# A change to a kernel

A Trainium2 kernel in raw Bass. Each change is traced through the code before it is run; then its result is given, and at the end why.

## The inputs

From the reference program:

~~~python
D_MODEL = 1024
BATCH = 1
SEQ = 256
DEPTH = 2
N_MIXERS = 2
RET_QK_DIM = 256
RET_HEADS = D_MODEL // RET_QK_DIM
RET_V_DIM = 2 * RET_QK_DIM
RET_QK = RET_HEADS * RET_QK_DIM
RET_V = RET_HEADS * RET_V_DIM
RET_CHUNK = 128
ROPE_BASE = 10000.0
DILATED_PAIRS = ((128, 1), (512, 4), (2048, 16))
ATT_GROUPS = 3
ATT_HEAD_DIM = 64
ATT_HEADS = D_MODEL // ATT_HEAD_DIM
ATT_GROUP_W = ATT_HEADS * ATT_HEAD_DIM
BAND_BLOCK = 128
NUM_BUCKETS = 32
MAX_DISTANCE = 2048
D_FF = ((8 * D_MODEL + 3 * 256 - 1) // (3 * 256)) * 256
DEEPNORM_ALPHA = (2 * DEPTH) ** 0.25
DEEPNORM_BETA = (8 * DEPTH) ** -0.25
LN_EPS = 1e-5
GN_EPS = 1e-5
D_MIX = D_MODEL
ATT_HEADS_2 = 8
ATT_HD = 64
D_ATT = ATT_HEADS_2 * ATT_HD
D_CONV = 256
CONV_GROUPS = 4
CONV_K = 31
D_RNN = 256
RNN_BLOCKS = 4
RNN_BD = D_RNN // RNN_BLOCKS
RNN_CONV_K = 4
RG_C = 8.0
Q_BLOCK = 128
EPS = 1e-6
Q0, Q1 = 0, D_ATT
K0, K1 = Q1, Q1 + D_ATT
V0, V1 = K1, K1 + D_ATT
F0, F1 = V1, V1 + ATT_HEADS_2
R0, R1 = C1, C1 + D_RNN
def setup_inputs(seed=0):
    out = dict(first_inputs(seed))
    for name, value in second_inputs(seed + 1).items():
        if name != "x":
            out[name + "_2"] = value
    return out
def setup_inputs(seed=0):
    import zlib
    import numpy as np
    out = dict(_drawn_inputs(seed))
    spreads = {}
    factors = {'rel_bias': 2.99,
     'norm1_g_2': 4.299,
     'conv_dw_b_2': 11.632,
     'conv_ln_g_2': 42.876,
     'conv_ln_b_2': 44.051,
     'rg_conv_b_2': 2.8,
     'rg_b_r_2': 24.07,
     'rg_b_i_2': 8.0,
     'norm2_g_2': 29.693,
     'final_g_2': 35.296}
    for name, (base, spread) in spreads.items():
        noise = np.random.default_rng([zlib.crc32(name.encode()), seed]).standard_normal(out[name].shape)
        drawn = base * np.exp(spread * noise) if base else spread * noise
        out[name] = __import__('jax').numpy.asarray(drawn.astype(out[name].dtype))
    for name, factor in factors.items():
        out[name] = (out[name] * factor).astype(out[name].dtype)
    return out
~~~

## The kernel

This version passes the check below. Parts that the changes do not touch are left out, as marked.

~~~python
from contextlib import ExitStack
import numpy as np
import concourse.bass as bass
from concourse import mybir
F32 = mybir.dt.float32
F32R = mybir.dt.float32r
U32 = mybir.dt.uint32
ACT = mybir.ActivationFunctionType
ALU = mybir.AluOpType
AX = mybir.AxisListType.X
P = 128
T = 256
D = 1024
DB = D // P
TILE = 1024
NC_T = T // P
RH, RQ, RV = 4, 256, 512
RVB = RH * RV // P
FF = 2816
FU = FF // P // 2
G3, AH, HD = 3, 16, 64
# ... lines 22 to 25 left out
H2 = 8
# ... lines 27 to 29 left out
RG_C = 8.0
PICK_STEPS = 47
FULL_ROWS, SHORT = 3, 4
CANDS = 16 * FULL_ROWS + SHORT * (16 - FULL_ROWS)
MASKED = -1e30
LOWEST = -3.0e38
RET0 = 0
RET_V, RET_QK, RET_G, RET_O = 16, 16, 32, 48
FFN_TILES = 6 * FU
ATT_TILES = 80
B2_TILES = 21 + 8 + 16 + 128 + 128
U_PICK, U_FREE = 56, 62
U_STEPS, U_LATE = 64, 66
START = {"ret": 0, "ffn0": 64, "att": 64 + FFN_TILES, "ffn1": 64 + FFN_TILES + ATT_TILES}
# ... lines 44 to 46 left out
EV = {"ret": 0, "ffn0": 32, "att": 32 + 4 * FU, "ffn1": 32 + 4 * FU + 48}
EV["b0"] = EV["ffn1"] + 4 * FU
EV["b1"] = EV["b0"] + 161
B_FIRST, B_VALUES, B_REST = [0, 5, 6, 1, 3, 2, 4], 17, [9, 13, 10, 14, 11, 15, 12, 16, 7, 8]
# ... lines 51 to 62 left out
def build(nc, stream, x_in, consts, ret_c, att_c, vecs, rg_w, keys, scratch, out):
    with ExitStack() as ctx:
        def sb(name, cols, dt=F32):
            return ctx.enter_context(nc.sbuf_tensor(name, [P, *cols], dt))
        def sem(name):
            return ctx.enter_context(nc.semaphore(name))
# ... lines 69 to 76 left out
        wh = [sb(f"wh{i}", [DB, P], F32R) for i in range(4)]
        mh, ml = sb("mh", [4, T], F32R), sb("ml", [4, T], F32R)
        cst = sb("cst", [NCONST])
# ... lines 80 to 86 stand in the diff
        ps = ctx.enter_context(nc.psum_tensor("ps", [P, 8, 512], F32))
        ps_a, ps_t, ps_x = ps[:, 0:4, :], ps[:, 4:6, :], ps[:, 6:8, :]
        acc = ps_a.rearrange("p a (b t) -> p (a b) t", b=2)
        def ar(off, *shape):
            n = int(np.prod(shape))
            v = arena[:, off:off + n]
            if len(shape) == 2:
                v = v.rearrange("p (a b) -> p a b", a=shape[0])
            elif len(shape) == 3:
                v = v.rearrange("p (a b c) -> p a b c", a=shape[0], b=shape[1])
            elif len(shape) == 4:
                v = v.rearrange("p (a b c d) -> p a b c d", a=shape[0], b=shape[1], c=shape[2])
            return v
        ident, ones = cst[:, C_ID:C_ID + P], cst[:, C_ONE:C_ONE + P]
# ... lines 101 to 103 left out
        ln_rows = ar(3072, 2, D)
# ... lines 105 to 110 left out
        norm_rows = nc.dram_tensor("norm_rows", (104, P), F32, kind="Internal").ap()
# ... lines 112 to 114 left out
        sd, rsq = ar(29696, 2, 384), ar(30720, 4, T)
        rstat = ar(10880, 2, 2, T)
        fg, fu, fm = ar(8192, 2, 512), ar(9216, 2, 512), ar(10240, 2, 512)
# ... lines 118 to 124 stand in the diff
            "p (g j) -> p g j", g=G3) for s in range(2)] for n in range(2)]
# ... lines 126 to 130 left out
        ast = ar(2048, 2, 8)
        q2, k2, v2 = ar(8192, 4, T), ar(9216, 4, T), ar(10240, NC_T, 512)
        fz = ar(11264, 6, T)
        ca, cg = ar(12800, 2, T), ar(13312, 2, T)
# ... lines 135 to 147 stand in the diff
            n = int(np.prod(shape))
            names = " ".join("abcd"[:len(shape)])
            return picks[:, off:off + n].rearrange(f"p ({names}) -> p {names}",
# ... lines 151 to 169 left out
        w_hi, w_lo, mm_done, evac = sem("w_hi"), sem("w_lo"), sem("mm_done"), sem("evac")
# ... lines 171 to 174 left out
        dve_step, act_step = sem("dve_step"), sem("act_step")
        n_acc0, n_half, n_row, n_mu, n_zc, n_std, n_by, n_turned, n_hi, n_lo, n_up = (
            sem(f"norm_{s}") for s in "first_chunk second_chunk_half residual mean centred std diagonal turned "
            "hi lo updated".split())
        rows_in_vec, rows_copied, rows_stored, ln_in = (
            sem(f"norm_rows_{s}") for s in "turned copied stored loaded".split())
        rope_mm, rope_done = sem("rope_mm"), sem("rope_done")
        r_s, r_sd, r_y, r_yg, r_sq, r_var, r_std, r_out = (
            sem(f"ret_{s}") for s in "scores decayed y gated squares var std out".split())
        f_mid = sem("ffn_mid")
        silu_done, q_scaled = sem("silu_of_sums_done"), sem("att_queries_scaled")
        b_vec, b_vecc, b_store = sem("bias_vec"), sem("bias_vec_copied"), sem("bias_stored")
        b_in = [sem(f"bias_in{n}") for n in range(4)]
        a_shared, a_s1 = sem("att_scores_bank_shared"), sem("att_scores1")
        a_s, a_b, a_m1, a_m, a_e, a_p, a_t, a_tc, a_o, a_oc, a_hi, a_lo = (
            sem(f"att_{s}") for s in "scores biased max1 max exp probs turned turned_copied out out_copied hi lo".split())
        z_done, cum_done = sem("forget_z"), sem("forget_cum")
# ... lines 192 to 204 stand in the diff
        g_put, g_late = sem("peer_gates_put"), sem("peer_late_weighted")
        o_ready, o_stored = sem("out_ready"), sem("out_stored")
        block = ctx.enter_context(nc.Block())
        NORMS = [("ln", "acc", V_LNG, V_LNB), ("ln", "acc", V_LNG + 8, V_LNB + 8),
# ... lines 209 to 213 left out
        ln_before = [sum(m == "ln" for m, *_ in NORMS[:k]) for k in range(10)]
# ... lines 215 to 221 left out
        def _(sp):
# ... lines 223 to 225 left out
            def rows_behind(b):
# ... lines 227 to 233 left out
                if h == 0 and g == 0:
                    sp.wait_ge(b_store, 16)
# ... lines 236 to 242 stand in the diff
                    sp.wait_ge(mm_done, b - 3)
# ... lines 244 to 285 left out
            for n, (c, a, z) in enumerate(OUT_PIECES):
                sp.wait_ge(o_ready, n + 1)
                sp.dma_start(out[c * P:(c + 1) * P, a:z], o_rows[:, c, a:z]).then_inc(o_stored, 16)
            sp.wait_ge(o_stored, 16 * len(OUT_PIECES))
        @block.gpsimd
        def _(pool):
            pool.dma_start(xr[:, :, :], x_in.rearrange("(c p) d -> p c d", p=P)).then_inc(x_in_s, 16)
# ... lines 293 to 322 stand in the diff
        def _(act):
            A = nc.scalar.activation
            steps = [0]
            def link(ins):
                steps[0] = steps[0] + 1
                ins.then_inc(act_step, 1)
                act.wait_ge(act_step, steps[0])
            def hi(b, i=None, body=0):
                if i is None and b >= TILES:
                    return
                n = 0 if i is None else i
                act.wait_ge(raw_ready[b % 4], 16 * (b // 4 + 1) + n * (4 * body))
                if b >= 4:
                    act.wait_ge(mm_done, (b - 3) + n * body)
                A(wh[b % 4][:, :, :], raw[:, b % 4, :].rearrange("p (a b) -> p a b", a=DB), ACT.Copy) \
                    .then_inc(w_hi, 1)
# ... lines 339 to 356 left out
            def silu_of_sum(e, n, dst, i=None, body=0):
                act.wait_ge(evac, e + 1 + (0 if i is None else i * body))
                A(dst, sums[:, n % 2, :], ACT.Silu).then_inc(silu_done, 1)
# ... lines 360 to 375 left out
            def norm(k, nxt=None, before=0, after=0):
                kind, source, gain, bias = NORMS[k]
                eps = vec[:, V_EPS1:V_EPS1 + 1] if kind == "ln" else vec[:, V_EPS2:V_EPS2 + 1]
                for n in range(before):
                    hi(nxt + n)
                A(unused, ones[:, 0:1], ACT.Sqrt)
                for c in range(NC_T):
                    if kind == "ln":
                        act.wait_ge(n_mu, 2 * ln_before[k] + c + 1)
                        link(A(squares, xr[:, c, :], ACT.Square, accum_out=nst[:, c, 2:3], bias=nst[:, c, 1:2]))
                    elif source is None:
                        act.wait_ge(n_up, 2 * ln_before[k - 1] + c + 1)
                        link(A(squares, xr[:, c, :], ACT.Square, accum_out=nst[:, c, 2:3]))
                    elif c == 0:
                        act.wait_ge(n_row, row_before[k] + 1)
                        link(A(squares, xr[:, c, :], ACT.Square, accum_out=nst[:, c, 2:3]))
                    else:
                        act.wait_ge(n_row, row_before[k] + 2)
                        link(A(squares[:, 0:512], xr_halves[:, 1, 0, :], ACT.Square, accum_out=nst[:, 1, 5:6]))
                        link(A(nst[:, 1, 6:7], nst[:, 1, 5:6], ACT.Identity, bias=eps, scale=1.0 / D))
                        act.wait_ge(n_row, row_before[k] + 3)
                        link(A(squares[:, 512:D], xr_halves[:, 1, 1, :], ACT.Square, accum_out=nst[:, 1, 2:3]))
                        eps = nst[:, 1, 6:7]
                    A(nst[:, c, 3:4], nst[:, c, 2:3], ACT.Sqrt, bias=eps, scale=1.0 / D).then_inc(n_std, 1)
                    if c == 0 and k == 4:
                        hi(nxt + 1)
                for n in range(before, before + after):
                    hi(nxt + n)
                if k in (3, 8):
                    return
                for b in range(DB):
                    act.wait_ge(n_turned, split_before[k] + b + 1)
                    if kind == "ln":
                        A(xh[:, b, :], zT[b], ACT.Identity, bias=vec[:, bias + b:bias + b + 1]).then_inc(n_hi, 1)
                    else:
                        A(xh[:, b, :], zT[b], ACT.Copy, scale=vec[:, gain + b:gain + b + 1]).then_inc(n_hi, 1)
# ... lines 412 to 463 left out
            def ffn(k):
                name = f"ffn{k}"
                g0, e0, u0 = START[name], EV[name], PAIR[name]
                def a_tiles(g, e, u, i=None):
                    for j in range(4):
                        hi(g + j + 2, i, 12)
                        if j < 2:
                            silu_of_sum(e + j, j, fg[:, u % 2, j * T:(j + 1) * T], i, 8)
                def pair(u, tile, i=None):
# ... lines 473 to 479 stand in the diff
                    for v in range(2):
                        b = g0 + 4 + 6 * v
                        a_tiles(b, e0 + 4 + 4 * v, v + 1, i)
                        hi(b + 4 + 2, i, 12)
                        pair(v + 1, b, i)
                        hi(b + 5 + 2, i, 12)
            ffn(0)
            norm(1, START["att"], 1, 1)
# ... lines 488 to 494 stand in the diff
                      sums[:, i // 2 % 2, :].rearrange("p (c t) -> p c t", c=NC_T)[:, :, ::-1],
                      ACT.Copy, scale=HD ** -0.5).then_inc(q_scaled, 1)
            for i in range(6):
                att_tile(0, i)
                if i == 3:
                    act.wait_ge(b_vec, 1)
                    for g in range(G3):
                        A(bv[0:AH, g, :], ps_a[0:AH, g, 0:384], ACT.Copy).then_inc(b_vecc, 1)
            values(g0 + 6, 4, 24, av)
            def exps1(h):
                act.wait_ge(a_m1, h + 1)
                A(probs_at[h % 4][:, 0:768], probs_at[h % 4][:, 0:768], ACT.Exp, bias=ast[:, h % 2, 2:3],
                  accum_out=ast[:, h % 2, 4:5]).then_inc(act_step, 1)
                steps[0] += 1
            def exps0(h):
                act.wait_ge(a_m, h + 1)
                A(probs_at[h % 4][:, 768:1152], probs_at[h % 4][:, 768:1152], ACT.Exp, bias=ast[:, h % 2, 3:4],
                  accum_out=ast[:, h % 2, 5:6]).then_inc(a_e, 1)
            def turned(h):
                dst = turned_at[h % 2]
# ... lines 515 to 567 left out
            for k in range(2):
# ... lines 569 to 576 left out
                n0 = AH + H2 * k
                def exps2(h):
                    s = h % 2
# ... lines 580 to 589 stand in the diff
                    A(p2T[h % 2], ps_x[:, 0, 0:384], ACT.Copy).then_inc(a_tc, 1)
                def out2(j):
                    act.wait_ge(a_o, n0 + 2 * j + 2)
                    A(o2[:, j, :], ps_x[:, 1, 0:T], ACT.Copy).then_inc(a_oc, 2)
                def heads_hi(j):
                    act.wait_ge(a_oc, n0 + 2 * j + 2)
                    A((mh[:, 1 + j, :] if j < 3 else xh[:, 3, :]), o2[:, j, :], ACT.Copy).then_inc(a_hi, 1)
                for p in range(27):
                    hi(g0 + p + 2)
                    if p < 7 or 11 <= p < 21:
                        dst, func, kw = dsts[B_FIRST[p] if p < 7 else B_REST[p - 11]]
                        evacuate(g0 + p, e0 + (p if p < 7 else p - 4), dst, func, **kw)
                    j = (p - 13) // 2
                    if p == 1:
# ... lines 604 to 607 left out
                        A(fz[0:H2, 3, :], fz[0:H2, 2, :], ACT.Ln, bias=ones[0:H2, 0:1]).then_inc(z_ln, 1)
                    elif p == 5:
                        act.wait_ge(rg_mm, k + 1)
                        for b in range(2):
                            c = 2 * k + b
                            A(rr[:, b, :], ps_a[:, 0, b * T:(b + 1) * T], ACT.Sigmoid,
                              bias=vec[:, V_BR + c:V_BR + c + 1]).then_inc(rg_sig, 1)
# ... lines 615 to 623 stand in the diff
                    elif 13 <= p < 23 and p % 2:
                        if p == 13:
                            act.wait_ge(rg_m2, k + 1)
                            A(mu, mu, ACT.Sqrt).then_inc(rg_mult, 1)
# ... lines 628 to 742 left out
        def _(dve):
            V = nc.vector
            steps = [0]
            def link(ins, wait=True):
                steps[0] = steps[0] + 1
                ins.then_inc(dve_step, 1)
                if wait:
                    dve.wait_ge(dve_step, steps[0])
            def lo(b, i=None, body=0):
                if i is None and b >= TILES:
                    return
                n = 0 if i is None else i
                dve.wait_ge(w_hi, b + 1 + n * body)
                V.tensor_tensor(wl[b % 4][:, :, :], raw[:, b % 4, :].rearrange("p (a b) -> p a b", a=DB),
                                wh[b % 4][:, :, :].bitcast(F32), ALU.subtract).then_inc(w_lo, 1)
# ... lines 758 to 773 left out
            def norm(k, nxt=None, before=0, after=0, first_sum=None):
                kind, source, gain, bias = NORMS[k]
                ln, split = kind == "ln", k not in (3, 8)
# ... lines 777 to 785 left out
                def row1():
                    dve.wait_ge(mm_done, acc_tiles(k))
                    residual(k, 1, (1,))
                    if ln:
                        dve.wait_ge(n_row, row_before[k] + 3)
                        V.tensor_scalar(nst[:, 1, 1:2], nst[:, 1, 0:1], nst[:, 1, 5:6], -1.0 / D,
                                        ALU.add, ALU.mult).then_inc(n_mu, 1)
                def centred(c):
                    if c == 0:
                        dve.wait_ge(ln_in, 16 * (ln_before[k] + 1))
                    dve.wait_ge(n_mu, 2 * ln_before[k] + c + 1)
                    V.scalar_tensor_tensor(out=zc[:, c, :], in0=xr[:, c, :], scalar=nst[:, c, 1:2],
                                           in1=ln_rows[:, 0, :], op0=ALU.add, op1=ALU.mult).then_inc(n_zc, 1)
                def scaled(c):
                    dve.wait_ge(n_std, 2 * k + c + 1)
                    link(V.reciprocal(nst[:, c, 4:5], nst[:, c, 3:4]))
                    if split:
                        V.tensor_scalar(by_rstd[:, c, :], ident, nst[:, c, 4:5], None, ALU.mult).then_inc(n_by, 1)
                def updated(c):
                    V.scalar_tensor_tensor(out=xr[:, c, :], in0=zc[:, c, :], scalar=nst[:, c, 4:5],
                                           in1=ln_rows[:, 1, :], op0=ALU.mult, op1=ALU.add).then_inc(n_up, 1)
# ... lines 807 to 815 left out
                else:
# ... lines 817 to 819 left out
                    row1_half()
                    if not ln:
                        scaled(0)
                    if k == 8:
                        dve.wait_ge(ln_in, 16 * 5)
                        out_piece(*OUT_PIECES[0])
                    row1()
                    if ln:
                        scaled(0)
# ... lines 829 to 851 left out
                            .then_inc(n_lo, 1)
# ... lines 853 to 863 stand in the diff
            dve.wait_ge(vec_in, 16)
            V.tensor_tensor(head_rows[:, :], ident[:, 0:H2], ident[:, 32:32 + H2], ALU.add).then_inc(rows_in, 1)
            lam = vec[:, V_LAM:V_LAM + 4]
            link(V.tensor_scalar(spw[:, 0, :], lam, -1.0, None, ALU.mult))
            V.tensor_tensor(spw[:, 1, :], spw[:, 0, :], lam, ALU.max).then_inc(sp_abs, 1)
# ... lines 869 to 878 left out
            for n in range(17, 0, -2):
                link(V.tensor_tensor(spw[:, 5, :], spw[:, 5, :], spw[:, 4, :], ALU.mult))
# ... lines 881 to 888 stand in the diff
                    if m % 4 == 3:
                        n = m // 4
                        dve.wait_ge(mm_done, g0 + m + 1)
# ... lines 892 to 937 left out
            for n in range(16):
# ... lines 939 to 961 left out
                elif n == 12:
                    ret_gate(2)
# ... lines 964 to 970 stand in the diff
            dve.wait_ge(silu_done, 16)
# ... lines 972 to 980 left out
            def a_sums(k, g, e, u, j, i=None):
                n = 0 if i is None else i
                if j < 2:
                    dve.wait_ge(silu_done, 16 + 2 * FU * k + 2 * u + n * 4)
# ... lines 985 to 991 stand in the diff
                silus = 16 + 2 * FU * k
                def mid(u, e, i=None):
                    n = 0 if i is None else i
                    dve.wait_ge(evac, e + n * 8)
                    dve.wait_ge(silu_done, silus + 2 * u + 2 + n * 4)
# ... lines 997 to 1006 stand in the diff
# ... lines 1007 to 1017 left out
            def qk_sum(p, i):
                g, e, m = g0 + (24 + 6 * p if p else 0) + i, e0 + 6 * p + i, 8 * (i // 2) + p
                if i % 2:
                    sum_halves(g, e, ak[:, m, :])
                else:
                    n = 3 * p + i // 2
# ... lines 1024 to 1045 stand in the diff
                dve.wait_ge(b_in[h % 4], 16 * G3 * (h // 4 + 1))
# ... lines 1047 to 1053 stand in the diff
                s, probs = h % 2, probs_at[h % 4]
                dve.wait_ge(a_s, h + 1)
# ... lines 1056 to 1068 stand in the diff
                V.tensor_tensor(low[:, p, :], ao[:, p, :], high[:, p, :].bitcast(F32), ALU.subtract).then_inc(a_lo, 1)
# ... lines 1070 to 1096 left out
            outs_lo(6)
# ... lines 1098 to 1104 stand in the diff
            for k in range(2):
                g0, e0 = START[f"b{k}"], EV[f"b{k}"]
                link(V.memset(cpad[:, :, 0:32], 0.0), wait=False)
                link(V.memset(xrp[:, :, 0:4], 0.0), wait=False)
                link(V.memset(decay_r.bitcast(F32), 0.0))
                n0 = AH + H2 * k
# ... lines 1111 to 1129 left out
                def taps(first, end, blocks=(0, 1)):
                    for t in range(first, end):
                        for b in blocks:
                            w = V_CW + (2 * k + b) * CK + t
                            src = cpad[:, b, t + 2:t + 2 + T]
                            if t == 0:
                                c = V_CB + 2 * k + b
                                ins = V.tensor_scalar(cy[:, b, :], src, vec[:, w:w + 1], vec[:, c:c + 1],
                                                      ALU.mult, ALU.add)
                            else:
                                ins = V.scalar_tensor_tensor(out=cy[:, b, :], in0=src, scalar=vec[:, w:w + 1],
                                                             in1=cy[:, b, :], op0=ALU.mult, op1=ALU.add)
                            if t == CK - 1 and b == 1:
# ... lines 1143 to 1153 stand in the diff
                    V.tensor_tensor(low, o2[:, j, :], high.bitcast(F32), ALU.subtract).then_inc(a_lo, 1)
                def mixed_lo(hi_done, lo_done, first):
# ... lines 1156 to 1170 left out
                short_taps(3)
# ... lines 1172 to 1179 stand in the diff
                conv_in(0)
# ... lines 1181 to 1183 left out
                conv_in(1)
# ... lines 1185 to 1193 stand in the diff
                lo(g0 + 11)
                taps(6, 8)
                lo(g0 + 12)
                dve.wait_ge(mm_done, g0 + 11)
# ... lines 1198 to 1216 stand in the diff
                    att2_scale(2 * j + 1)
                    if j:
# ... lines 1219 to 1226 stand in the diff
                    link(V.tensor_tensor_scan(hs[:, b, :], aa[:, b, :], bt[:, b, :], 0.0, ALU.mult, ALU.add),
                         wait=(b == 1))
                dve.wait_ge(evac, e0 + 17)
                V.tensor_tensor(o2[:, 6:8, :], hs, gg, ALU.mult).then_inc(rg_o, 1)
# ... lines 1231 to 1415 left out
        def _(pe):
# ... lines 1417 to 1456 left out
            def tile_b(b, u, j, first=False, last=False, i=None, body=0, ustep=0):
# ... lines 1458 to 1460 left out
                for c in range(NC_T):
                    t = slice(c * P, (c + 1) * P)
                    for h in range(2):
                        ins = passes(ps_a[:, 2 * c + h, :], (mh[:, s, t], ml[:, s, t]),
                                     (wh[b % 4][:, 4 * h:4 * h + 4, :].rearrange("p a b -> p (a b)"),
                                      wl[b % 4][:, 4 * h:4 * h + 4, :].rearrange("p a b -> p (a b)")),
                                     first, last, skip=True)
                ins.then_inc(mm_done, 1)
            def last_tiles(b, slots):
# ... lines 1470 to 1486 left out
                    ins = block(n, 1, 0)
# ... lines 1488 to 1504 stand in the diff
                    for kb in range(2):
                        high, low = mixed(2 * part + kb)
# ... lines 1507 to 1510 left out
                wait_part(part)
# ... lines 1512 to 1539 left out
            def norm(k):
                kind, source = NORMS[k][0], NORMS[k][1]
                for c in range(NC_T):
                    pe.wait_ge(n_by, split_before[k] // 4 + c + 1)
                    if kind == "ln":
                        pe.wait_ge(n_zc, 2 * ln_before[k] + c + 1)
                    for b in (0, 1, 4, 5, 6, 7, 2, 3) if c == 0 else range(6):
                        if (c, b) == (0, 2) and source is not None:
                            pe.wait_ge(n_row, row_before[k] + 3)
                        turn(k, c, b)
# ... lines 1550 to 1725 left out
            def att_mixed(d):
# ... lines 1727 to 1735 stand in the diff
                    if i == 0:
# ... lines 1737 to 1753 left out
            pe.wait_ge(a_m, AH)
            pe.wait_ge(a_tc, 3 * AH - 6)
            att_out(3)
# ... lines 1757 to 1764 stand in the diff
            norm(4)
            for k in range(2):
                g0, e0 = START[f"b{k}"], EV[f"b{k}"]
# ... lines 1768 to 1774 stand in the diff
                    ins.then_inc(rg_mm, 1)
                def att2_scores(j):
                    if j:
                        pe.wait_ge(a_e, n0 + 2 * j)
                    else:
                        pe.wait_ge(rg_sig, 4 * (k + 1))
# ... lines 1781 to 1869 left out
                last_parts(g0 + 27, B_PARTS[3], b_mixed, b_part)
# ... lines 1871 to 1877 stand in the diff
                        for h in (2 * j, 2 * j + 1):
# ... lines 1879 to 1882 left out
                        ins.then_inc(p_s, 1)
# ... lines 1884 to 2016 left out
        taps = v.shape[1]
# ... lines 2018 to 2020 left out
    rg_w = np.zeros((2, P, 2, 2, P), np.float32)
# ... lines 2022 to 2025 left out
    keys = np.stack([a["peer_k1_2"], a["peer_k2_2"]], 1).transpose(0, 4, 1, 2, 3)
# ... lines 2027 to 2041 left out
~~~

## The check

Each version is built for the chip and then run in the instruction-level simulator with its race detector on. The run must end, and the outputs must be finite and agree with the reference within bounds. A version can fail by a data race, a semaphore race, a deadlock, NaN or inf, wrong values, a read of memory that it has not written, or a refusal by the build. The simulator fills memory that was never written with NaN and refuses most reads of bytes that still belong to an earlier tile.

## Change 1, to the kernel above

~~~diff
--- before.py
+++ after.py
@@ -80,7 +80,8 @@
         vec = sb("vec", [NVEC])
         pickT = sb("pickT", [3, T])
         picks = sb("picks", [2240])
-        rate = sb("rate", [4])
+        rates = sb("rates", [3, 4])
+        rate, rate_neg, rate_twice = (rates[:, m, :] for m in range(3))
         head_rows = sb("head_rows", [H2], F32R)
         ident_r, tri_r, decay_r = mh[:, 0, 0:P], mh[:, 0, P:T], ml[:, 0, :]
         unused = picks[:, 2239:2240]
@@ -118,7 +119,8 @@
         aq, ak, av = ar(8192, 24, T), ar(14336, 24, T), ar(20480, NC_T, G3 * D)
         ac = ar(26624, NATT)
         bv = ar(27904, G3, 384)
-        bs = ar(2112, 4, G3, T)
+        bs = [picks[:, off:off + G3 * T].rearrange("p (a b) -> p a b", a=G3) for off in (0, G3 * T)]
+        bs += [ar(off, G3, T) for off in (2112, 26624)]
         probs_at = [ar(29056 if n < 2 else 5184, 2, 1152)[:, n % 2, :] for n in range(4)]
         turned_at = [ar(31360, 1152), ar(27904, 1152)]
         scores_at = [[ps[:, 3 * n:3 * n + 3, :].rearrange("p a b -> p (a b)")[:, 768 * s:768 * (s + 1)].rearrange(
@@ -135,13 +137,13 @@
         cpad, cy = ar(13824, 2, T + 32), ar(14400, 2, T)
         xrp, xc = ar(14912, 2, T + 4), ar(15440, 2, T)
         gg, rr, ri = ar(15952, 2, T), ar(16464, 2, T), ar(16976, 2, T)
-        la, aa, th, mu, bt, hs = (ar(17488 + 512 * i, 2, T) for i in range(6))
+        a2, aa, th, mu, bt, hs = (ar(17488 + 512 * i, 2, T) for i in range(6))
         csq, cstd = ar(20560, 2, T), ar(21072, 2, T)
         spw = ar(0, 8, 4)
         bd = ar(21632, 2, 2, P)
         p2, o2 = ar(22144, 2, 384), ar(23296, DB, T)
         p2T = [ar(22912, 384), ar(26112, 384)]
-        st2 = ar(25344, 2, 8)
+        st2 = ar(25344, 2, 10)
         pq, pk = ar(8192, 16, T), ar(12288, 2, H2, P)
         sc = ar(28672, NC_T * H2, 2, P)
         def pick_part(off, *shape):
@@ -192,13 +194,14 @@
         z_abs, z_ln = sem("forget_abs"), sem("forget_ln")
         cv_y, cv_mean, cv_cen, cv_sq, cv_var, cv_std, cv_n, cv_o = (
             sem(f"conv_{s}") for s in "y mean centred squares var std normed out".split())
-        bd_in, xc_done, rg_mm, rg_sig, rg_la, rg_exp, rg_m2, rg_mult, rg_o = (
-            sem(s) for s in "bd_in rnn_x rnn_mm rnn_sigmoid rnn_log_a rnn_exp rnn_m2 rnn_mult rnn_out".split())
+        k_in = [sem(f"keys_in{j}") for j in range(4)]
+        bd_in, xc_done, rg_mm, rg_sig, rates_in, rg_exp, rg_m2, rg_mult, rg_o = (
+            sem(s) for s in "bd_in rnn_x rnn_mm rnn_sigmoid rnn_rates rnn_exp rnn_m2 rnn_mult rnn_out".split())
         sp_abs, sp_exp = sem("rate_abs"), sem("rate_exp")
         mask_in, rows_in = sem("mask_rounded"), sem("head_rows_in")
         cv_hi, cv_lo, rg_hi, rg_lo = sem("conv_hi"), sem("conv_lo"), sem("rnn_hi"), sem("rnn_lo")
-        k_in, p_s, p_sc, pick_step, p_exp, p_e, p_t, p_tc = (
-            sem(s) for s in "keys_in peer_scores peer_scores_copied peer_pick_step peer_exp "
+        p_s, p_sc, pick_step, p_exp, p_e, p_t, p_tc = (
+            sem(s) for s in "peer_scores peer_scores_copied peer_pick_step peer_exp "
             "peer_picked peer_turned peer_turned_copied".split())
         g_hot, g_gated = sem("peer_onehots"), sem("peer_gated_rows")
         g_mm, g_mul = sem("peer_gates"), sem("peer_weighted")
@@ -236,7 +239,7 @@
                     sp.wait_ge(n_up, 4)
                 if h >= 4:
                     sp.wait_ge(a_b, h - 3)
-                sp.dma_start(bs[:, h % 4, g, :], bass.AP(
+                sp.dma_start(bs[h % 4][:, g, :], bass.AP(
                     scratch.tensor, (g * AH + h) * 384, [[1, P], [1, T]])).then_inc(b_in[h % 4], 16)
             def one_by_one(first, sources):
                 for b, g in enumerate(sources, first):
@@ -293,30 +296,39 @@
             pool.dma_start(vec[:, :], vecs).then_inc(vec_in, 16)
             pool.wait_ge(x_turned, 4)
             pool.dma_start(rc, ret_c).then_inc(retc_in, 16)
-            def gains(k):
-                pool.dma_start(ln_rows, bass.AP(norm_rows.tensor, 8 * k * P, [[0, P], [32 * P, 2], [1, D]])) \
-                    .then_inc(ln_in, 16)
+            def gains(k, first=None):
+                for n in range(8):
+                    if first is not None:
+                        pool.wait_ge(mm_done, first + 3 * n)
+                    pool.dma_start(ln_rows[:, n // 4, n % 4 * T:(n % 4 + 1) * T],
+                                   bass.AP(norm_rows.tensor, 32 * P * (n // 4) + 8 * k * P + n % 4 * T, [[0, P], [1, T]])) \
+                        .then_inc(ln_in, 16)
             pool.wait_ge(rows_copied, 1)
             pool.dma_start(norm_rows, vec_rows[0:104, :]).then_inc(rows_stored, 16)
             pool.wait_ge(rows_stored, 16)
-            gains(0)
-            pool.wait_ge(n_up, 2)
-            gains(1)
+            gains(0, RET_G)
             pool.wait_ge(n_lo, split_before[1])
             pool.dma_start(ac[0:33, :], att_c).then_inc(attc_in, 16)
+            pool.wait_ge(n_up, 2)
+            gains(1, START["ffn0"] + 8)
             pool.wait_ge(b_vecc, G3)
             pool.dma_start(scratch.rearrange("g h x -> h g x"), bv[0:AH, :, :]).then_inc(b_store, 16)
             pool.wait_ge(b_store, 16)
             pool.wait_ge(n_up, 4)
-            pool.wait_ge(a_b, AH)
-            gains(2)
+            gains(2, START["att"] + 34)
             pool.wait_ge(n_up, 6)
-            gains(3)
+            gains(3, START["ffn1"] + 8)
             for k in range(2):
+                g0 = START[f"b{k}"]
                 pool.wait_ge(n_lo, split_before[5 + 2 * k])
-                pool.dma_start(bd, rg_w[k]).then_inc(bd_in, 16)
+                for m in range(2):
+                    pool.wait_ge(mm_done, g0 + 1 + m)
+                    pool.dma_start(bd[:, m, :, :], rg_w[k, :, m, :, :]).then_inc(bd_in, 16)
                 pool.wait_ge(n_lo, split_before[6 + 2 * k])
-                pool.dma_start(pk, keys[k]).then_inc(k_in, 16)
+                for j in range(4):
+                    pool.wait_ge(mm_done, g0 + 30 + 3 * j)
+                    for m in range(2):
+                        pool.dma_start(pk[:, m, 2 * j:2 * j + 2, :], keys[k, :, m, 2 * j:2 * j + 2, :]).then_inc(k_in[j], 16)
             pool.wait_ge(m_lo, PAIR["b1"] + 10)
             pool.dma_start(ln_rows[:, 0, :], bass.AP(norm_rows.tensor, V_FIN * P, [[0, P], [1, D]])).then_inc(ln_in, 16)
         @block.scalar
@@ -473,7 +485,12 @@
                     n = 0 if i is None else i
                     act.wait_ge(f_mid, FU * k + u + 1 + n * 2)
                     pair_hi(fm[:, u % 2, :].rearrange("p (a t) -> p a t", a=2), u0 + u, i, 2, tile, 12)
-                a_tiles(g0, e0, 0)
+                for j in range(2):
+                    hi(g0 + j + 2)
+                for j in range(2):
+                    silu_of_sum(e0 + j, j, fg[:, 0, j * T:(j + 1) * T])
+                for j in range(2, 4):
+                    hi(g0 + j + 2)
                 pair(0, g0)
                 with act.Fori(0, (FU - 1) // 2) as i:
                     A(unused, ones[:, 0:1], ACT.Silu)
@@ -488,7 +505,8 @@
             g0, e0 = START["att"], EV["att"]
             def att_tile(p, i):
                 g, m = g0 + (24 + 6 * p if p else 0) + i, 8 * (i // 2) + p
-                hi(g + 2)
+                for b in range(g + 2, g + 3) if p or i > 1 else range(g + 2, g + 4 - 2 * i):
+                    hi(b)
                 if i % 2 == 0:
                     act.wait_ge(evac, e0 + 6 * p + i + 1)
                     A(aq[:, m, :].rearrange("p (c t) -> p c t", c=NC_T),
@@ -580,10 +598,10 @@
                     act.wait_ge(a_m, n0 + h + 1)
                     if h >= 2:
                         act.wait_ge(a_t, n0 + h - 1)
-                    A(p2[:, s, 0:256], ps[:, s, 0:256], ACT.Exp, bias=st2[:, s, 2:3],
-                      accum_out=st2[:, s, 4:5]).then_inc(act_step, 1)
-                    A(p2[:, s, 256:384], ps[:, s, 256:384], ACT.Exp, bias=st2[:, s, 3:4],
-                      accum_out=st2[:, s, 5:6]).then_inc(a_e, 1)
+                    A(p2[:, s, 0:256], ps[:, s, 0:256], ACT.Exp, bias=st2[:, s, 3:4],
+                      accum_out=st2[:, s, 5:6]).then_inc(act_step, 1)
+                    A(p2[:, s, 256:384], ps[:, s, 256:384], ACT.Exp, bias=st2[:, s, 4:5],
+                      accum_out=st2[:, s, 6:7]).then_inc(a_e, 1)
                     steps[0] += 1
                 def turned2(h):
                     act.wait_ge(a_t, n0 + h + 1)
@@ -615,9 +633,12 @@
                             A(ri[:, b, :], ps_a[:, 1, b * T:(b + 1) * T], ACT.Sigmoid,
                               bias=vec[:, V_BI + c:V_BI + c + 1]).then_inc(rg_sig, 1)
                     elif p == 8:
-                        act.wait_ge(rg_la, k + 1)
-                        A(aa, la, ACT.Exp).then_inc(rg_exp, 1)
-                        A(th, la, ACT.Tanh, scale=-1.0).then_inc(rg_exp, 1)
+                        act.wait_ge(rates_in, 1)
+                        act.wait_ge(rg_sig, 4 * (k + 1))
+                        for dst, func, by in ((a2, ACT.Exp, rate_twice), (aa, ACT.Exp, rate), (th, ACT.Tanh, rate_neg)):
+                            for b in range(2):
+                                c = 2 * k + b
+                                A(dst[:, b, :], rr[:, b, :], func, scale=by[:, c:c + 1]).then_inc(rg_exp, 1)
                     elif p == 10:
                         act.wait_ge(mm_done, g0 + 11)
                         A(v2[:, 0, :], ps_a[:, 2, :], ACT.Copy).then_inc(v_rows[0], 1)
@@ -853,11 +874,11 @@
                 for n in range(before, before + after):
                     lo(nxt + n)
                 if ln:
-                    for c in range(NC_T):
-                        lo(nxt + 2 + c)
-                        updated(c)
-                        if c == 0 and first_sum is not None:
-                            first_sum()
+                    for n in range(3):
+                        lo(nxt + 2 + n)
+                        first_sum(n)
+                        if n:
+                            updated(n - 1)
             lo(0)
             lo(1)
             dve.wait_ge(const_in, 16)
@@ -881,8 +902,10 @@
                 link(V.tensor_scalar(spw[:, 5, :], spw[:, 5, :], 1.0 / n, None, ALU.add))
             link(V.tensor_tensor(spw[:, 5, :], spw[:, 5, :], spw[:, 3, :], ALU.mult))
             link(V.tensor_scalar(spw[:, 0, :], spw[:, 0, :], 0.0, -RG_C, ALU.max, ALU.mult))
-            link(V.scalar_tensor_tensor(out=rate[:, :], in0=spw[:, 5, :], scalar=-2.0 * RG_C,
+            link(V.scalar_tensor_tensor(out=rate, in0=spw[:, 5, :], scalar=-2.0 * RG_C,
                                         in1=spw[:, 0, :], op0=ALU.mult, op1=ALU.add))
+            link(V.tensor_scalar(rate_neg, rate, -1.0, None, ALU.mult), wait=False)
+            V.tensor_scalar(rate_twice, rate, 2.0, None, ALU.mult).then_inc(rates_in, 1)
             def values(g0, n0, count, dst):
                 for m in range(count):
                     lo(g0 + m + 2)
@@ -964,7 +987,6 @@
                     ret_scale(2)
                 elif n == 13:
                     ret_recip(3)
-                elif n == 14:
                     y3 = ry[:, 12:16, :]
                     V.tensor_tensor(y3, acc[:, 4:8, :], rstat[:, 1, 1, :].unsqueeze(1).to_broadcast([P, 4, T]),
                                     ALU.mult).then_inc(r_yg, 1)
@@ -985,7 +1007,7 @@
                     sum_halves(g + j, e + j, sums[:, j, :], i, 12)
                 else:
                     sum_halves(g + j, e + j, fu[:, u % 2, (j - 2) * T:(j - 1) * T], i, 12)
-            norm(0, START["ffn0"], 1, 1, lambda: a_sums(0, START["ffn0"], EV["ffn0"], 0, 0))
+            norm(0, START["ffn0"], 1, 1, lambda j: a_sums(0, START["ffn0"], EV["ffn0"], 0, j))
             def ffn(k):
                 name = f"ffn{k}"
                 g0, e0, u0 = START[name], EV[name], PAIR[name]
@@ -997,10 +1019,8 @@
                     V.tensor_tensor(fm[:, u % 2, :], fg[:, u % 2, :], fu[:, u % 2, :], ALU.mult).then_inc(f_mid, 1)
                 def rest(u, i=None):
                     pair_lo(fm[:, u % 2, :].rearrange("p (a t) -> p a t", a=2), u0 + u, i, 2)
-                a_sums(k, g0, e0, 0, 1)
-                for j in range(2, 4):
-                    lo(g0 + j + 2)
-                    a_sums(k, g0, e0, 0, j)
+                lo(g0 + 5)
+                a_sums(k, g0, e0, 0, 3)
                 mid(0, e0 + 4)
                 rest(0)
                 with dve.Fori(0, (FU - 1) // 2) as i:
@@ -1024,22 +1044,16 @@
                     if n >= 2:
                         dve.wait_ge(q_scaled, n - 1)
                     sum_halves(g, e, sums[:, i // 2 % 2, :])
-            norm(1, START["att"], 1, 1, lambda: qk_sum(0, 0))
-            for i in range(1, 6):
-                if i >= 2:
-                    lo(g0 + i + 2)
+            norm(1, START["att"], 1, 1, lambda i: qk_sum(0, i))
+            for i in range(3, 6):
+                lo(g0 + i + 2)
                 qk_sum(0, i)
             values(g0 + 6, 4, 24, av)
-            def softmax_max(n, s, st, views):
-                dve.wait_ge(a_s, n + 1)
-                for c, v in enumerate(views):
-                    link(V.tensor_reduce(st[:, s, c:c + 1], v, AX, ALU.max), wait=(c == 1))
-                V.tensor_scalar(st[:, s, 2:4], st[:, s, 0:2], -1.0, None, ALU.mult).then_inc(a_m, 1)
-            def softmax_scale(n, s, st, probs):
+            def softmax_scale(n, sums_of, inverse, probs):
                 dve.wait_ge(a_e, n + 1)
-                link(V.reciprocal(st[:, s, 6:8], st[:, s, 4:6]))
-                link(V.tensor_scalar(probs[0], probs[0], st[:, s, 6:7], None, ALU.mult), wait=False)
-                V.tensor_scalar(probs[1], probs[1], st[:, s, 7:8], None, ALU.mult).then_inc(a_p, 1)
+                link(V.reciprocal(inverse, sums_of))
+                link(V.tensor_scalar(probs[0], probs[0], inverse[:, 0:1], None, ALU.mult), wait=False)
+                V.tensor_scalar(probs[1], probs[1], inverse[:, 1:2], None, ALU.mult).then_inc(a_p, 1)
             def att_max1(h):
                 s, probs = h % 2, probs_at[h % 4]
                 dve.wait_ge(a_s1, h // 2 * 2 + 2)
@@ -1047,7 +1061,7 @@
                 if h >= 4:
                     dve.wait_ge(a_t, h - 3)
                 link(V.tensor_tensor_reduce(out=probs[:, 0:768].rearrange("p (g j) -> p g j", g=G3),
-                                            in0=scores_at[h >= AH - 2][s], in1=bs[:, h % 4, :, :], scale=1.0,
+                                            in0=scores_at[h >= AH - 2][s], in1=bs[h % 4], scale=1.0,
                                             scalar=LOWEST, op0=ALU.add, op1=ALU.max, accum_out=ast[:, s, 0:1]))
                 V.tensor_scalar(ast[:, s, 2:3], ast[:, s, 0:1], -1.0, None, ALU.mult).then_inc(a_m1, 1)
             def att_max0(h):
@@ -1056,13 +1070,13 @@
                 V.tensor_tensor_reduce(out=probs[:, 768:1152].rearrange("p (g j) -> p g j", g=G3),
                                        in0=ps[:, scores0_bank[h >= AH - 2][s], 0:384].rearrange(
                                            "p (g j) -> p g j", g=G3),
-                                       in1=bs[:, h % 4, :, P:T], scale=1.0, scalar=LOWEST,
+                                       in1=bs[h % 4][:, :, P:T], scale=1.0, scalar=LOWEST,
                                        op0=ALU.add, op1=ALU.max, accum_out=ast[:, s, 1:2]).then_inc(a_b, 1)
                 dve.wait_ge(a_b, h + 1)
                 V.tensor_scalar(ast[:, s, 3:4], ast[:, s, 1:2], -1.0, None, ALU.mult).then_inc(a_m, 1)
             def att_scale(h):
                 probs = probs_at[h % 4]
-                softmax_scale(h, h % 2, ast, (probs[:, 0:768], probs[:, 768:1152]))
+                softmax_scale(h, ast[:, h % 2, 4:6], ast[:, h % 2, 6:8], (probs[:, 0:768], probs[:, 768:1152]))
             def outs_lo(p):
                 dve.wait_ge(a_hi, p + 1)
                 high, low = (mh, ml) if p < 4 else (xh, xl)
@@ -1098,7 +1112,7 @@
             lo(g0 + 78)
             lo(g0 + 79)
             outs_lo(7)
-            norm(2, START["ffn1"], 1, 1, lambda: a_sums(1, START["ffn1"], EV["ffn1"], 0, 0))
+            norm(2, START["ffn1"], 1, 1, lambda j: a_sums(1, START["ffn1"], EV["ffn1"], 0, j))
             ffn(1)
             norm(3, START["b0"], 1)
             norm(4, START["b0"])
@@ -1143,11 +1157,15 @@
                                 ins.then_inc(cv_y, 1)
                             else:
                                 link(ins, wait=(b == blocks[-1]))
-                def att2_max(h):
-                    s = h % 2
-                    softmax_max(n0 + h, s, st2, (ps[:, s, 0:256], ps[:, s, 256:384]))
+                def att2_max(j):
+                    dve.wait_ge(a_s, n0 + 2 * j + 2)
+                    link(V.tensor_reduce(st2[:, :, 0:3], ps[:, 0:2, 0:384].rearrange("p s (c j) -> p s c j", c=3),
+                                         AX, ALU.max))
+                    link(V.tensor_tensor(st2[:, :, 1:2], st2[:, :, 0:1], st2[:, :, 1:2], ALU.max))
+                    V.tensor_scalar(st2[:, :, 3:5], st2[:, :, 1:3], -1.0, None, ALU.mult).then_inc(a_m, 2)
                 def att2_scale(h):
-                    softmax_scale(n0 + h, h % 2, st2, (p2[:, h % 2, 0:256], p2[:, h % 2, 256:384]))
+                    softmax_scale(n0 + h, st2[:, h % 2, 5:7], st2[:, h % 2, 7:9],
+                                  (p2[:, h % 2, 0:256], p2[:, h % 2, 256:384]))
                 def heads_lo(j):
                     dve.wait_ge(a_hi, DB + 4 * k + j + 1)
                     high, low = (mh[:, 1 + j, :], ml[:, 1 + j, :]) if j < 3 else (xh[:, 3, :], xl[:, 3, :])
@@ -1172,8 +1190,7 @@
                 lo(g0 + 6)
                 dve.wait_ge(z_ln, k + 1)
                 link(V.tensor_tensor(z[0], z[0], z[3], ALU.subtract))
-                link(V.memset(z[2], 1.0))
-                link(V.tensor_tensor_scan(z[4], z[2], z[0], 0.0, ALU.mult, ALU.add))
+                link(V.tensor_tensor_scan(z[4], ones[0:H2, 0:1].to_broadcast([H2, T]), z[0], 0.0, ALU.mult, ALU.add))
                 link(V.tensor_scalar(z[5], z[4], -1.0, None, ALU.mult))
                 link(V.tensor_copy(decay_r[0:H2, :], z[5]))
                 V.tensor_tensor(decay_r[32:32 + H2, :], z[5], decay_r[0:H2, :].bitcast(F32), ALU.subtract)                     .then_inc(cum_done, 1)
@@ -1185,9 +1202,7 @@
                 taps(0, 3, (1,))
                 lo(g0 + 9)
                 dve.wait_ge(rg_sig, 4 * (k + 1))
-                link(V.tensor_tensor(la, rr, rate[:, 2 * k:2 * k + 2].unsqueeze(2).to_broadcast([P, 2, T]), ALU.mult),
-                     wait=False)
-                V.tensor_tensor(bt, ri, xc, ALU.mult).then_inc(rg_la, 1)
+                link(V.tensor_tensor(bt, ri, xc, ALU.mult))
                 taps(3, 4, (1,))
                 lo(g0 + 10)
                 taps(4, 6)
@@ -1198,19 +1213,17 @@
                 V.tensor_copy(v2[:, 1, :], ps_a[:, 3, :]).then_inc(v_rows[1], 1)
                 taps(8, 9)
                 lo(g0 + 13)
-                dve.wait_ge(rg_exp, 2 * (k + 1))
-                link(V.tensor_scalar(mu, th, 1.0, None, ALU.add))
-                link(V.reciprocal(mu[:, 0, :], mu[:, 0, :]))
+                dve.wait_ge(rg_exp, 6 * (k + 1))
+                V.scalar_tensor_tensor(out=mu, in0=a2, scalar=1.0, in1=th, op0=ALU.add, op1=ALU.mult) \
+                    .then_inc(rg_m2, 1)
+                taps(9, 11)
                 lo(g0 + 14)
-                link(V.reciprocal(mu[:, 1, :], mu[:, 1, :]))
-                V.scalar_tensor_tensor(out=mu, in0=th, scalar=2.0, in1=mu, op0=ALU.mult, op1=ALU.mult) \
-                    .then_inc(rg_m2, 1)
-                t = 9
+                taps(11, 13)
+                t = 13
                 for j in range(4):
                     lo(g0 + 15 + 2 * j)
                     taps(t, t + 2)
-                    att2_max(2 * j)
-                    att2_max(2 * j + 1)
+                    att2_max(j)
                     taps(t + 2, t + 3)
                     att2_scale(2 * j)
                     lo(g0 + 16 + 2 * j)
@@ -1219,8 +1232,8 @@
                         heads_lo(j - 1)
                     t += 3
                     if j < 3:
-                        taps(t, t + 2)
-                        t += 2
+                        taps(t, t + 1)
+                        t += 1
                 dve.wait_ge(rg_mult, k + 1)
                 link(V.tensor_tensor(bt, bt, mu, ALU.mult))
                 for b in range(2):
@@ -1488,17 +1501,18 @@
                 ins.then_inc(n_half, 1)
                 for n in range(len(slots)):
                     block(n, 1, 1).then_inc(mm_done, 1)
-            def out_part(b, first, h, part, mixed, wait_part):
+            def out_part(b, first, h, part, mixed, wait_part, kbs=(0, 1)):
                 wait_tile(b, None, 0)
                 wait_part(part)
-                for kb in range(2):
+                for kb in kbs:
                     high, low = mixed(2 * part + kb)
                     for c in range(NC_T):
                         t = slice(c * P, (c + 1) * P)
                         ins = passes(ps_a[:, 2 * c + h, :], (high[:, t], low[:, t]),
                                      (wh[b % 4][:, kb:DB:2, :], wl[b % 4][:, kb:DB:2, :]),
                                      first and kb == 0, False, skip=True)
-                ins.then_inc(mm_done, 1)
+                if kbs[-1] == 1:
+                    ins.then_inc(mm_done, 1)
             def last_parts(b, part, mixed, wait_part):
                 def block(c, h):
                     t, w = slice(c * P, (c + 1) * P), (b + h) % 4
@@ -1727,9 +1741,9 @@
                 return (mh[:, d, :], ml[:, d, :]) if d < 4 else (xh[:, d, :], xl[:, d, :])
             def att_part(part):
                 pe.wait_ge(a_lo, 2 * part + 2)
-            def att_out(j):
+            def att_out(j, kbs=(0, 1)):
                 part, h = ATT_OUT[j]
-                out_part(g0 + 72 + j, part == 0, h, part, att_mixed, att_part)
+                out_part(g0 + 72 + j, part == 0, h, part, att_mixed, att_part, kbs)
             for p in range(1, DB):
                 for i in range(6):
                     tile_sums(g0 + 24 + 6 * p + i, e0 + 6 * p + i)
@@ -1757,8 +1771,9 @@
             att_turn(14)
             att_out(4)
             att_turn(15)
-            att_out(5)
+            att_out(5, (0,))
             att_values(7)
+            att_out(5, (1,))
             last_parts(g0 + 78, 3, att_mixed, att_part)
             norm(2)
             ffn(1)
@@ -1768,7 +1783,7 @@
                 n0 = AH + H2 * k
                 def rnn_gates():
                     pe.wait_ge(xc_done, k + 1)
-                    pe.wait_ge(bd_in, 16 * (k + 1))
+                    pe.wait_ge(bd_in, 2 * 16 * (k + 1))
                     for m in range(2):
                         for b in range(2):
                             ins = M(ps_a[:, m, b * T:(b + 1) * T], bd[:, m, b, :], xc[:, b, :], start=True, stop=True)
@@ -1871,7 +1886,7 @@
                 norm(5 + 2 * k)
                 def key_scores(j):
                     pe.wait_ge(evac, e0 + 17 + 4 * j + 4)
-                    pe.wait_ge(k_in, 16 * (k + 1))
+                    pe.wait_ge(k_in[j], 32 * (k + 1))
                     for c in range(NC_T):
                         if j >= 2:
                             pe.wait_ge(p_sc, 8 * k + 2 * j + c - 3)
~~~

### Trace

1. The hunks in order.
- `rates` is three rows of 4, viewed as `rate`, `rate_neg`, `rate_twice`.
- `bs` becomes a list: picks 0 and 768, arena 2112 and 26624.
- `la` is renamed `a2`; `st2` gets 10 columns.
- `k_in` becomes four semaphores; `rg_la` gives way to `rates_in`.
- The SP bias DMA indexes the list.
- Pool's `gains` becomes eight DMAs, each adding 16 to `ln_in`. `bd` takes two DMAs and `pk` eight.
- ACT reorders `hi` and silu in ffn, merges two `hi` calls in att, moves the exps2 columns and issues six activations for the gates.
- DVE's ln norm loops over three sums; `rates_in` is added. The `y3` block moves to n == 13.
- `a_sums` and `qk_sum` heads move into norm. The softmax max is done per pair, the scan uses a broadcast of ones, and the gate arithmetic and taps are redistributed.
- PE: `out_part` can be split by kb; `bd_in` is waited at 32(k+1) and `k_in[j]` at 32(k+1).

2. Rates. DVE writes `rate` under `link`, then `rate_neg`, then `rate_twice` with the `rates_in` increment. ACT waits `rates_in` 1 and reads all three. Does the increment cover `rate_neg`, issued with `wait=False`? Both are DVE instructions on a strict FIFO engine, and the increment is on the later one. `mu = (a2 + 1) * th` with th = tanh(-la) equals 1 - exp(2la), which is what the old formula gave. ACT issues 3 × 2 = 6 increments per k, and DVE waits `6 * (k + 1)`. The counts agree.

3. Bias buffers. Slot 2 ends at 2112 + 768 = 2880, below `ln_rows` at 3072. Slot 3 is 26624..27392, on top of `ac`, and ends below `bv` at 27904. The SP DMA for h = 0 waits `b_store` 16, which follows `b_vecc`, which follows the ACT copies of the bias product. Any other readers of `ac` would be in left-out lines. With slots 0 and 1 in picks, no bias buffer overlaps `ln_rows` any longer, so dropping `a_b` AH exposes no printed overlap.

4. The ln loop on DVE. Norm 0: lo(66), sum 0, lo(67), sum 1, updated(0), lo(68), sum 2, updated(1); then `lo(g0 + 5)`, sum 3. ACT issues hi 66, hi 67, silu 0, silu 1, hi 68, hi 69. DVE's lo(68) needs hi(68), which is behind silu 1, which needs evac of sum 1, already issued. No cycle. Whether `zc` shares bytes with `fu` depends on a left-out line.

5. Norm 3 is called with no `first_sum`, and the None guard is gone. Is `first_sum(n)` called with None, which Python would refuse? Four gains plus the old final `16 * 5` make norm 3 an ln norm. In the old code, reaching this block in norm 3 would run lo(b0 + 2) before updated(0). ACT returns from norm 3 and gets past norm 4's first chunk only with `n_up` from those updates, so hi(b0 + 2) could not precede them and the old version would have hung. It passed, so norm 3 leaves by an earlier, left-out branch. The None is not reached.

6. Merged hi in att: p = 0, i = 0 gives range(g0+2, g0+4), both tiles; i = 1 gives range(g0+3, g0+3), empty; i = 2 gives g0+4. Each tile comes once.

7. Pair softmax. `att2_max(j)` waits `a_s` n0+2j+2 and reads ps banks 0 and 1 as [P,2,3,128]. It yields three maxima, folds the first two into column 1, negates columns 1..2 into 3..4, and adds 2 to `a_m`. exps2 uses biases 3 and 4 and sums 5 and 6; the inverses are 7..8. `a_m` advances by 2 per pair, matching n0+h+1. The next pair's overwrite of `st2` follows `att2_scale(2j+1)`, which waited `a_e` for both heads. The taps count 13 + 4·3 + 3·1 + 3 = 31, counting t + 3 in each of four trips as 12 and three single taps as 3: 13 + 12 + 3 = 28, so three remain.

8. Correcting that sum: each trip does `taps(t, t+2)`, `taps(t+2, t+3)` and the printed `t += 3`, but a left-out stretch in the body sits between `att2_scale(2 * j)` and `att2_scale(2 * j + 1)`. The old schedule was 9, with `t += 3` twice per trip: 9 + 24 + 6 = 39 would exceed 31 unless only one `t += 3` exists; with one it is 9 + 12 + 6 = 27. The second form leaves four short of 31, so old start 9 with one more tap per trip, 9 + 16 + 6 = 31, fits; the new form is 13 + 16 + 3 = 32 by that reading, and a split line could change it. The printed lines show only that one `lo`/taps line per half is hidden, so no verdict is possible here.

9. Pool loads. `bd`: two DMAs, 32 per k, and PE waits `2 * 16 * (k + 1)`, the full total. `pk`: per j two DMAs of 16, and PE waits `k_in[j]` 32(k+1), again a full total. Query tiles for part j end at g0+29+4j+3, so `mm_done` g0+30+3j is reached first. No hang.

10. `gains`. For k = 0, Pool issues eight DMAs behind mm_done 32, 35, .. 53, each `.then_inc(ln_in, 16)`; the total is 128. Where is it consumed? `dve.wait_ge(ln_in, 16 * (ln_before[k] + 1))` stands in `centred` and no hunk touches it. For norm 0 it waits 16, for norm 1 it waits 32, for norm 3 it waits 64. The totals needed are 128, 256 and 512. At k == 8, `dve.wait_ge(ln_in, 16 * 5)` waits 80 against 528.

11. Does another wait order the eight pieces before the read? Pool waits `mm_done` before issuing, and that orders issue only. The Trainium skill's DMA page says DMAs on one queue are not ordered in completion, and that two in flight sharing a semaphore can fill each other's count. So 16 may be met by any of the eight, or by a mix of their engine increments. `centred(0)` then reads all 1024 columns of `ln_rows[:, 0, :]`, and `updated` reads row 1, with nothing ordering pieces 1..7. In norm 1 the wait at 32 is already met by norm 0's leftovers, so the new gains are read with no order at all.

12. Remaining: `att_out(5, (0,))` then `(1,)` keeps `first` False and increments `mm_done` once, at kb 1. It calls `wait_tile` twice, which is harmless for threshold waits. The scan's ones broadcast reads `cst`, loaded long before.

13. Weighing: the unchanged `ln_in` thresholds are a certain fault, met first at norm 0. The wait for 16 comes before the read, and eight unordered increments can meet it, so a semaphore race should be reported first. The data race on `ln_rows` behind it is the close second. The tap count stays open and would come later.

Verdict before the run: it fails with a semaphore race (chance of passing: 4 in 100).

### Result

The version failed with a semaphore race.

~~~text
SemaphoreRace: DVE (I-5440) waits for semaphore $136 norm_rows_loaded >= 16, which can be met by Pool (I-696) (incremented it to 16) and also by Pool (I-710) (incremented it to 128): on hardware the wait may pass after either.
~~~

## Trying a fix

Steps 10 and 11 found this. DVE's `norm_rows_loaded` >= 16 is the unchanged wait in `centred`; Pool's increments to 16 and to 128 are the ends of `gains(0)`. Both printed `ln_in` waits must count whole loads: 128 per norm, and 528 at `k == 8`.

~~~diff
--- before.py
+++ after.py
@@ -814,5 +814,5 @@
                 def centred(c):
                     if c == 0:
-                        dve.wait_ge(ln_in, 16 * (ln_before[k] + 1))
+                        dve.wait_ge(ln_in, 8 * 16 * (ln_before[k] + 1))
                     dve.wait_ge(n_mu, 2 * ln_before[k] + c + 1)
                     V.scalar_tensor_tensor(out=zc[:, c, :], in0=xr[:, c, :], scalar=nst[:, c, 1:2],
@@ -843,5 +843,5 @@
                         scaled(0)
                     if k == 8:
-                        dve.wait_ge(ln_in, 16 * 5)
+                        dve.wait_ge(ln_in, 16 * (8 * 4 + 1))
                         out_piece(*OUT_PIECES[0])
                     row1()
~~~

Each wait now asks for the full total. Increments of the next `gains` follow `n_up` of the current norm, so they come after the wait. The last piece of each load needs `mm_done` 53 for norm 0, within the tiles before that norm, and likewise later, so no deadlock is expected. Left open are a left-out `ln_in` wait, the tap total of step 8 and overlaps of `zc` with the sums written before `updated`. Chance of passing: 73 in 100.

The patched version passed the check.

The run confirms the two `ln_in` totals in the check; the patched version was not run on a chip. The patch cures the fault: each wait now asks for every piece loaded so far. The wait in `centred(0)` covers both rows, as it did when one DMA loaded them; `centred` reads row 0 alone, and no printed wait stands for row 1 before `updated`. The split loads and the rest of the change stay, and no run tested the 528 line alone.

## Why change 1 failed

The deciding rule is in the Trainium skill's DMA page: DMAs in flight on one semaphore can fill each other's count, so only the full total says that all data has landed. Before the change each load was one DMA, so every multiple of 16 was a full total. A chip would be exposed too: DVE may read columns of `ln_rows` that have not landed. Wrong numbers on a chip were not shown.

The trace in hindsight. The forecast was right; step 10 decided it, and step 11 gave the DMA rule.

Step 8 is false: "a left-out stretch in the body sits between `att2_scale(2 * j)` and `att2_scale(2 * j + 1)`". The hunks and markers leave nothing out there. A trip takes three taps, plus one in three trips: 13 + 12 + 3 = 28. The old form gave 9 + 12 + 6 = 27, so its readings of 31 and 32 fall. Step 7's opening sum of 31 ends in a 3 that no printed line takes; its 28, three remaining, stands; the last taps likely lie in left-out lines.

Step 5 inferred an unseen early exit, and step 4 left the bytes of `zc` open. The patched version keeps all these lines, so the check found no fault in the tap count, the None or that overlap.

To carry over. When one DMA is split into several on the same semaphore, recompute every wait on that semaphore, including a later wait that an earlier batch's surplus already satisfies. Pieces in flight together need the full running total. A smaller total is enough only where the reader does not need the pieces left out, and their increments are ordered after the wait or after the increments that it counts.
